# A change to a kernel

A Trainium2 kernel in raw Bass. Each change is traced through the code before it is run; then its result is given, and at the end why.

## The inputs

From the reference program:

~~~python
D_MODEL = 1024
BATCH = 1
SEQ = 512
DEPTH = 2
DEC_BATCH = 8
DEC_SEQ = 1
PAST_LEN = 4096
PAGE_SIZE = 128
N_EVEN = (DEPTH + 1) // 2
N_ODD = DEPTH // 2
CHUNK = 64
CONV_W = 4
EPS = 1e-6
DN_HEADS = 4
DN_DK = 128
DN_DV = 128
DN_QK = DN_HEADS * DN_DK
DN_V = DN_HEADS * DN_DV
DN_CONV_DIM = 2 * DN_QK + DN_V
SSM_HEADS = 8
SSM_P = 64
SSM_INNER = SSM_HEADS * SSM_P
SSM_GROUPS = 2
SSM_N = 128
SSM_CONV_DIM = SSM_INNER + 2 * SSM_GROUPS * SSM_N
MIX_EVEN = DN_V + SSM_INNER
IN_EVEN = DN_CONV_DIM + 2 * DN_HEADS + DN_V + SSM_INNER + SSM_CONV_DIM + SSM_HEADS
GLA_HEADS = 4
GLA_DK = 128
GLA_DV = 256
GLA_K = GLA_HEADS * GLA_DK
GLA_V = GLA_HEADS * GLA_DV
GLA_LR = 16
GLA_NORMALIZER = 16.0
IN_ODD = 2 * GLA_K + 2 * GLA_V + GLA_LR
PEER_HEADS = 8
PEER_DQ = 256
PEER_NKEYS = 128
PEER_TOPK = 16
PEER_N = PEER_NKEYS * PEER_NKEYS
PEER_BLOCK = 256
kernel_name = "hybrid_gdn_ssd_gla_peer_step"
~~~

The reference program's inputs, by name, type and shape:

~~~text
x_prompt: float32 [1, 512, 1024]
x_sample: float32 [8, 1, 1024]
state_dn_conv: float32 [1, 8, 3, 1536]
state_dn: float32 [1, 8, 4, 128, 128]
state_ssm_conv: float32 [1, 8, 3, 1024]
state_ssm: float32 [1, 8, 8, 64, 128]
state_gla: float32 [1, 8, 4, 128, 256]
ln_mix: float32 [2, 1024]
ln_ffn: float32 [2, 1024]
ln_final: float32 [1024]
w_in_even: float32 [1, 1024, 3600]
w_out_even: float32 [1, 1024, 1024]
dn_conv_w: float32 [1, 4, 1536]
dn_a_log: float32 [1, 4]
dn_dt_bias: float32 [1, 4]
dn_norm_w: float32 [1, 128]
ssm_conv_w: float32 [1, 4, 1024]
ssm_conv_b: float32 [1, 1024]
ssm_a_log: float32 [1, 8]
ssm_dt_bias: float32 [1, 8]
ssm_d: float32 [1, 8]
ssm_norm_w: float32 [1, 512]
w_in_odd: float32 [1, 1024, 3088]
gla_w_gate2: float32 [1, 16, 512]
gla_b_gate: float32 [1, 512]
gla_norm_w: float32 [1, 256]
w_out_odd: float32 [1, 1024, 1024]
peer_w_q: float32 [2, 1024, 2048]
peer_keys1: float32 [2, 8, 128, 128]
peer_keys2: float32 [2, 8, 128, 128]
peer_u: float32 [2, 16384, 1024]
peer_v: float32 [2, 16384, 1024]
~~~

## The kernel

This version passes the check below. Parts that the changes do not touch are left out, as marked.

~~~python
import concourse.bass as bass
from concourse import mybir
from contextlib import ExitStack
P = 128
D = 1024
KD = D // P
NP_TOK = 512
NS_TOK = 8
T = NP_TOK + NS_TOK
TH = T // 2
GROUPS = NP_TOK // P
EPS = 1e-6
NKEY = 128
TOPK = 16
PH = 8
TILE = 104
# ... lines 17 to 22 stand in the diff
WSLOTS = 4
GEMMS = [("even_in", 28), ("even_out", 8), ("query0", 16), ("odd_in", 24), ("odd_out", 8), ("query1", 16)]
BLOCKS = dict(GEMMS)
BASE = {name: sum(b for _, b in GEMMS[:k]) for k, (name, _) in enumerate(GEMMS)}
NBLOCKS = sum(BLOCKS.values())
# ... lines 28 to 35 left out
def build_program(nc, io):
# ... lines 37 to 40 left out
    X = mybir.AxisListType.X
    ds = bass.ds
    with ExitStack() as ctx:
# ... lines 44 to 46 left out
        def sem(name):
            if name not in sems:
                sems[name] = ctx.enter_context(nc.semaphore(name))
            return sems[name]
        xT = sb("xT", [P, KD, T])
        h_at = nc.sbuf_base
        hT = sb("hT", [P, KD, T])
# ... lines 54 to 68 left out
        arena = sb("arena", [P, ARENA])
        assert nc.sbuf_base == arena_at + 4 * ARENA
        ps = ctx.enter_context(nc.psum_tensor("ps", [P, 8, 512], f32))
        ident = masks[:, IDENT, :]
# ... lines 73 to 83 left out
            def take(self, *shape, dt=f32):
                n = 1
                for x in shape:
                    n *= x
                words = n // 2 if dt == f16 else n
                v = arena[:, self.at:self.at + words]
                self.at += words
                assert self.at <= self.end, (self.at, self.end)
                if dt != f32:
                    v = v.bitcast(dt)
                if len(shape) == 2:
                    v = v.rearrange("p (a b) -> p a b", a=shape[0])
                if len(shape) == 3:
                    v = v.rearrange("p (a b c) -> p a b c", a=shape[0], b=shape[1])
                return v
# ... lines 99 to 170 left out
        ulo = Region(pr.at).take_r("u_lo", 2, JG * KD, P)
        uring = pr.take(2, JG * KD, P)
# ... lines 173 to 176 left out
        stage = [pr.take(NKEY, TILE) for _ in range(2)]
        h0 = pr.at
        hot_i = pr.take(3, GT, NKEY)
        hot_j = pr.take(3, GT, NKEY)
# ... lines 181 to 184 left out
        ex = Region(r0 + NKEY * TILE, h0)
        hhi = ex.take_r("h_hi", KD, T)
        uhi = ex.take_r("u_hi", 2, JG * KD, P)
        vlo = Region(ex.at).take_r("v_lo", 2, JG, D)
        vring = ex.take(2, JG, D)
        ex = Region(r0, r0 + NKEY * TILE)
        vhi = ex.take_r("v_hi", 2, JG, D)
        gring = ex.take(2, NT * JG, TILE).rearrange("p s (n j) t -> p s n j t", j=JG)
        ex = Region(h0)
        alo = Region(ex.at).take_r("a_lo", 2, JG, T)
        hlo = at_byte("h_lo", h_at, KD, T)
        aring = ex.take(2, JG, T)
        ahi = ex.take_r("a_hi", 2, JG, T)
        tk = Region(r0)
        query = tk.take(2 * PH, T)
        score = tk.take(2 * PH, NKEY)
        cand = tk.take(PH, TOPK * TOPK)
        eq = tk.take(PH * TOPK, TOPK)
        topv = tk.take(2 * PH, TOPK)
        topi = tk.take(2 * PH, TOPK, dt=u32)
        topf = tk.take(2 * PH, TOPK)
        keys = tk.take(2 * PH, NKEY)
        bests = tk.take(PH, TOPK)
# ... lines 208 to 214 stand in the diff
        @block.sync
        def _(sp):
            n = 0
            for dst, src in ((masks[:, :, :], io["masks"]), (xT[:, :, :], io["xT"]), (ln[:, :, :], io["ln"]),
                             (conv_w[:, :, :], io["conv_w"]), (conv_b[:, :], io["conv_b"]),
                             (small_w[:, :, :], io["small_w"]), (glr_w[:, :, :], io["glr_w"]),
                             (head_w[:, :], io["head_w"]), (gate2[:, :], io["gate2"]),
                             (small_b[:, :], io["small_b"].to_broadcast([P, 16])),
                             (a_log[:, :], io["a_log"].to_broadcast([P, 12]))):
                sp.dma_start(dst, src).then_inc(sem("params"), 16)
                n += 1
            assert n == NLOADS
            def load_block(i, u, base):
                sp.dma_start(wring[:, u, :, :].rearrange("p k c -> p (k c)"),
                             io["weights"][ds(WSLOTS * i + (base + u), 1)].rearrange("a p c -> (a p) c"))\
                    .then_inc(sem(f"w_loaded{u}"), 16)
            def stream(name):
                base = BASE[name]
                if base == 0:
                    for u in range(WSLOTS):
                        load_block(0, u, 0)
                with sp.Fori(int(base == 0), BLOCKS[name] // WSLOTS) as i:
                    for u in range(WSLOTS):
# ... lines 238 to 247 stand in the diff
                def store_gates(n, slot):
                    sp.wait_ge(sem("gate_free"), n * GS + (L * NT * GS + GS + 3))
                    sp.dma_start(io["gates"][:, ds(n, 1)].rearrange("p a j t -> p (a j t)"),
                                 stage[slot].rearrange("p j t -> p (j t)")).then_inc(sem(f"stored{slot}"), 16)
# ... lines 252 to 277 stand in the diff
            experts(0)
            stream("odd_in")
            stream("odd_out")
# ... lines 281 to 283 left out
        def _(pool):
            pool.iota(iota[:, :], pattern=[[1, NKEY]], base=0, channel_multiplier=0,
                      allow_small_or_imprecise_dtypes=True).then_inc(sem("iota_ready"), 1)
            pool.dma_start(buf_c, io["conv_buf"]).then_inc(sem("buf_loaded"), 16)
            pool.wait_ge(sem("conv_done"), 21)
            pool.dma_start(io["o_conv_s"], new_c).then_inc(sem("stored"), 16)
            pool.dma_start(io["o_conv_p"], tail_c).then_inc(sem("stored"), 16)
            with pool.Fori(0, GROUPS) as g:
# ... lines 292 to 296 left out
            pool.dma_start(io["o_dn"][:, 0, :], s_dn.rearrange("p h d -> p (h d)")).then_inc(sem("stored"), 16)
            pool.dma_start(io["o_ssm"][:, 0, :], s_ssm).then_inc(sem("stored"), 16)
            pool.dma_start(sm_dn.rearrange("p a d -> p (a d)"), io["s_dn"]).then_inc(sem("even_states"), 16)
            pool.dma_start(sm_ssm.rearrange("p a d -> p (a d)"), io["s_ssm"]).then_inc(sem("even_states"), 16)
            pool.wait_ge(sem("even_sample"), 1)
            pool.dma_start(io["o_dn"][:, 1:9, :], sm_dn.rearrange("p (b h) d -> p b (h d)", b=NS_TOK))\
                .then_inc(sem("even_stored"), 16)
            pool.dma_start(io["o_ssm"][:, 1:9, :], sm_ssm).then_inc(sem("even_stored"), 16)
# ... lines 305 to 310 stand in the diff
                    pool.tensor_tensor(hot, hot, gT[:, ds(n * GT, GT)].rearrange("p (t a) -> p t a", a=1)
                                       .to_broadcast([P, GT, NKEY]), ALU.mult).then_inc(sem("hot_j_ready"), 1)
                with pool.Fori(0, NT) as n:
                    with pool.Fori(0, GS // GTURN) as i:
# ... lines 315 to 325 stand in the diff
            pool.dma_start(sm_gla.rearrange("p a d -> p (a d)"), io["s_gla"]).then_inc(sem("odd_states"), 16)
            pool.wait_ge(sem("odd_group"), GROUPS + 1)
            pool.dma_start(io["o_gla"][:, 0, :], s_gla.rearrange("p h d -> p (h d)")).then_inc(sem("odd_stored"), 16)
            pool.wait_ge(sem("odd_sample"), 1)
            pool.dma_start(io["o_gla"][:, 1:9, :], sm_gla.rearrange("p (b h) d -> p b (h d)", b=NS_TOK))\
# ... lines 331 to 333 left out
            pool.dma_start(io["o_y"], hT[:, :, :]).then_inc(sem("stored"), 16)
# ... lines 335 to 338 left out
        def _(pe):
            def mm(out, lhsT, rhs, start=True, stop=True):
                return pe.matmul(out, lhsT, rhs, start=start, stop=stop)
            def norm(k):
                pe.wait_ge(sem("squares_ready"), k + 1)
                for h in range(2):
                    for c in range(KD):
                        last = mm(ps[:, h, 0:TH], ones, nsq[:, c, h * TH:(h + 1) * TH], c == 0, c == KD - 1)
                last.then_inc(sem("ssq_ready"), 1)
            def gemm(name):
                base = BASE[name]
                with pe.Fori(0, BLOCKS[name] // WSLOTS) as i:
                    for u in range(WSLOTS):
                        pe.wait_ge(sem(f"w_loaded{u}"), i * 16 + 16 * (base // WSLOTS + 1))
                        pe.wait_ge(sem("gemm_free"), WSLOTS * i + (base + u + 1))
# ... lines 354 to 358 left out
            def root_sums(count, nblocks, per):
                pe.wait_ge(sem("sq4_ready"), count)
# ... lines 361 to 371 left out
            pe.wait_ge(sem("gemm_free"), BASE["even_out"] + 2)
# ... lines 373 to 461 left out
            for b in range(NS_TOK):
                for h in range(4):
                    last = mm(ps[:, b, h * P:(h + 1) * P], sm_r[:, h, b:b + 1].to_broadcast([P, P]), ident)
# ... lines 465 to 472 left out
            for b in range(NS_TOK):
                for k in range(4):
                    last = mm(ps[:, b, k * P:(k + 1) * P], sm_xd[:, k, b:b + 1].to_broadcast([P, P]), ident)
# ... lines 476 to 483 left out
            root_sums(4, 4, 2)
            pe.wait_ge(sem("mix_ready"), 1)
            gemm("even_out")
# ... lines 487 to 506 stand in the diff
                pe.wait_ge(sem("hot_j_ready"), k)
                pe.wait_ge(sem("gate_free"), k)
                for t in range(GT):
# ... lines 510 to 512 left out
            def experts(L):
                with pe.Fori(0, NT) as n:
                    with pe.Fori(0, GS // GTURN) as i:
# ... lines 516 to 518 left out
                def product(bank, w, w_hi, x, x_hi, first, final):
                    for h in range(2):
                        cols = slice(h * TH, (h + 1) * TH)
                        mm(ps[:, bank + h, 0:TH], w_hi, x[:, cols], first, False)
                        mm(ps[:, bank + h, 0:TH], w_hi, x_hi[:, cols], False, False)
                    for h in range(2):
                        cols = slice(h * TH, (h + 1) * TH)
# ... lines 526 to 565 stand in the diff
            pe.wait_ge(sem("h_ready"), 3)
            gemm("odd_in")
            pe.wait_ge(sem("gemm_free"), BASE["odd_out"] + 2)
            for h in range(2):
                for c in range(KD):
                    last = mm(ps[0:16, h, 0:TH], glr_w[:, c, :], hT[:, c, h * TH:(h + 1) * TH], c == 0, c == KD - 1)
# ... lines 572 to 579 left out
            with pe.Fori(0, GROUPS) as g:
# ... lines 581 to 586 left out
                for b in range(8):
                    last = pe.transpose(ps[:, 2 + b // 4, (b % 4) * P:(b % 4 + 1) * P], o_sl[:, 8 + b, :], ident)
# ... lines 589 to 592 left out
                for h in range(4):
                    last = pe.transpose(ps[:, 4, h * P:(h + 1) * P], kc[:, h, :], ident)
# ... lines 595 to 636 left out
        def _(act):
            def f(out, in_, func, **k):
                return act.activation(out, in_, func, **k)
# ... lines 640 to 645 left out
            def copies(name, dst):
                base = BASE[name]
                with act.Fori(0, BLOCKS[name] // WSLOTS) as i:
                    for u in range(WSLOTS):
                        act.wait_ge(sem("gemm_done"), WSLOTS * i + (base + u + 1))
                        f(dst[:, ds(WSLOTS * i + u, 1), :].rearrange("p a (b t) -> p (a b) t", b=2),
                          both(2 * (u % 2)), ACT.Copy).then_inc(sem("gemm_free"), 1)
# ... lines 653 to 658 stand in the diff
            norm(0)
            copies("even_in", proj)
            act.wait_ge(sem("gates_abs"), 1)
            f(g_abs, g_abs, ACT.Exp, scale=-1.0).then_inc(sem("act_gates"), 1)
            act.wait_ge(sem("act_gates"), 1)
            f(g_abs, g_abs, ACT.Ln, bias=eps[:, 2:3]).then_inc(sem("act_gates"), 1)
            f(neg_a, a_log[:, :], ACT.Exp).then_inc(sem("act_gates"), 1)
# ... lines 666 to 670 left out
            for r in range(2):
# ... lines 672 to 675 left out
                f(sq4.rearrange("p a (b t) -> p (a b) t", b=2), ps[:, :, 0:TH], ACT.Sqrt,
                  scale=(float(P), 1.0)[r], bias=eps[:, 1 - r:2 - r]).then_inc(sem("roots4_ready"), 1)
            with act.Fori(0, GROUPS) as g:
# ... lines 679 to 681 left out
                f(w_sl, conv[:, :, ds(g * P, P)], ACT.Copy).then_inc(sem("w_cut"), 1)
                at("dec_ready")
                f(dec, dec, ACT.Exp).then_inc(sem("dec_exp"), 1)
                f(egc, gct, ACT.Exp)
                f(erow, ps[:, 0:3, :].rearrange("p b (h i) -> p (b h) i", h=4), ACT.Exp).then_inc(sem("erow_ready"), 1)
                for l in range(1, LEVELS):
                    at("vt_mm", LEVELS - 1, l)
                    f(vt, bank4(6), ACT.Copy).then_inc(sem("vt_ready"), 1)
                at("wt_mm")
                f(wt, bank4(5), ACT.Copy, scale=-1.0).then_inc(sem("wt_ready"), 1)
                at("vn_mm")
                f(vn, bank4(6), ACT.Copy).then_inc(sem("vn_ready"), 1)
            act.wait_ge(sem("even_group"), GROUPS + 1)
            f(sm_val[0:NS_TOK, 0:12], g12[0:NS_TOK, 4, :], ACT.Exp).then_inc(sem("sm_exp"), 1)
            act.wait_ge(sem("even_sample"), 1)
            f(sq4, hT[:, 0:4, :], ACT.Square).then_inc(sem("sq4_ready"), 1)
            act.wait_ge(sem("sums4_ready"), 3)
            f(sq4.rearrange("p a (b t) -> p (a b) t", b=2), ps[:, :, 0:TH], ACT.Sqrt,
              scale=1.0 / P, bias=eps[:, 0:1]).then_inc(sem("roots4_ready"), 1)
            act.wait_ge(sem("ssm_gated"), 1)
            f(sq4, hT[:, 4:8, :], ACT.Square).then_inc(sem("sq4_ready"), 1)
            act.wait_ge(sem("sums4_ready"), 4)
            f(sq4[:, 0:2, :].rearrange("p a (b t) -> p (a b) t", b=2), ps[:, 0:4, 0:TH], ACT.Sqrt,
              scale=1.0 / 256, bias=eps[:, 0:1]).then_inc(sem("roots4_ready"), 1)
# ... lines 706 to 720 stand in the diff
                      ps[:, 2 * pair(s):2 * pair(s) + 2, :].rearrange("p b (t j) -> p j b t", j=NKEY), ACT.Copy)\
                        .then_inc(sem("gate_free"), 1)
                def tile(n, slot, stored):
                    act.wait_ge(sem(f"stored{slot}"), stored)
                    with act.Fori(0, GS // GTURN) as i:
                        for s in range(GTURN):
                            step(n, slot, GTURN * i + s, s)
                    step(n, slot, GS - 1, GTURN)
                with act.Fori(0, NT // 2) as i:
                    tile(2 * i, 0, 16 * i + 16 * (L * (NT // 2 + 1) + 1))
# ... lines 731 to 753 stand in the diff
                cut_u(0, 0)
                cut_u(1, 0)
                gelu(0, 0)
# ... lines 757 to 768 stand in the diff
            norm(2)
            copies("odd_in", oproj)
            act.wait_ge(sem("glr_mm"), 1)
            f(split(glrT[0:16]), both(0, 16), ACT.Copy).then_inc(sem("glr_ready"), 1)
            act.wait_ge(sem("gk_abs"), 1)
            f(gk2, gk2, ACT.Exp, scale=-1.0).then_inc(sem("act_gk"), 1)
            f(sm_a2, sm_a2, ACT.Exp, scale=-1.0).then_inc(sem("act_gk"), 1)
# ... lines 776 to 779 left out
            f(sm_a, sm_a, ACT.Exp, scale=1.0 / 16).then_inc(sem("sm_alpha"), 1)
            f(oproj[:, 16:24, :], oproj[:, 16:24, :], ACT.Silu).then_inc(sem("gates_silu"), 1)
            with act.Fori(0, GROUPS) as g:
# ... lines 783 to 785 left out
                f(gk_sl, gk[:, ds(g, 1), :].rearrange("p a b -> p (a b)"), ACT.Copy)
                f(o_sl, oproj[:, 0:16, ds(g * P, P)], ACT.Copy).then_inc(sem("odd_cut"), 1)
                at("v_mm")
                f(vtok, ps[:, 2:4, :].rearrange("p b (v i) -> p (b v) i", v=4), ACT.Copy).then_inc(sem("vtok_ready"), 1)
                at("dm_ready")
                f(e_q, dm, ACT.Exp)
                f(e_k, dm, ACT.Exp, scale=-1.0)
                f(e_b, bt, ACT.Exp)
                f(dl, dl, ACT.Exp).then_inc(sem("exps_ready"), 1)
            act.wait_ge(sem("odd_sample"), 1)
            f(o_sq, hT[:, :, :], ACT.Square).then_inc(sem("sq4_ready"), 1)
            act.wait_ge(sem("sums4_ready"), 5)
            f(o_r.rearrange("p a (b t) -> p (a b) t", b=2), ps[:, :, 0:TH], ACT.Sqrt,
# ... lines 799 to 803 left out
        def _(dve):
            tt, stt, tsc, cp = dve.tensor_tensor, dve.scalar_tensor_tensor, dve.tensor_scalar, dve.tensor_copy
            SUB, ADD, MUL = ALU.subtract, ALU.add, ALU.mult
            def signal(name):
                dve.drain()
                dve.sem_inc(sem(name), 1)
# ... lines 810 to 816 left out
            def residual(name):
                base = BASE[name]
                with dve.Fori(0, BLOCKS[name] // WSLOTS) as i:
                    for u in range(WSLOTS):
                        dve.wait_ge(sem("gemm_done"), WSLOTS * i + (base + u + 1))
                        x = xT[:, ds(WSLOTS * i + u, 1), :].rearrange("p a (b t) -> p (a b) t", b=2)
                        tt(x, both(2 * (u % 2)), x, ADD).then_inc(sem("gemm_free"), 1)
# ... lines 824 to 830 left out
            with dve.Fori(0, 20) as n:
                dve.wait_ge(sem("gemm_free"), n + 3)
# ... lines 833 to 842 left out
                dve.sem_inc(sem("conv_done"), 1)
# ... lines 844 to 885 left out
            with dve.Fori(0, GROUPS) as g:
# ... lines 887 to 916 left out
                tt(pmat, mask4(IDENT), pmat, SUB).then_inc(sem("p0_ready"), 1)
# ... lines 918 to 955 left out
                dve.sem_inc(sem("even_group"), 1)
# ... lines 957 to 1018 left out
            def top16(L, n, src, vals, idx, count):
                for k in range(count):
                    dve.max(vals(k)[:, 0:8], src(k))
                dve.drain()
                for k in range(count):
                    dve.max_index(idx(k)[:, 0:8], vals(k)[:, 0:8], src(k))
                dve.drain()
                for k in range(count):
                    dve.match_replace(out=src(k), in_to_replace=vals(k)[:, 0:8], in_values=src(k), imm_value=-3e38)
                dve.drain()
                for k in range(count):
                    dve.max(vals(k)[:, 8:16], src(k))
                dve.drain()
                for k in range(count):
                    dve.max_index(idx(k)[:, 8:16], vals(k)[:, 8:16], src(k))
                dve.drain()
            def peer(L):
                norm(2 * L + 1)
                R = slice(0, TILE)
                dve.wait_ge(sem("iota_ready"), 1)
                dve.wait_ge(sem("keys_loaded"), 16 * (L + 1))
                signal("topk_free")
                with dve.Fori(0, NT) as n:
                    dve.wait_ge(sem("score_ready"), n + (L * NT + 1))
                    cp(iota16, iota[:, 0:TOPK])
                    top16(L, n, lambda k: score[R, k, :], lambda k: topv[R, k, :], lambda k: topi[R, k, :], 2 * PH)
                    dve.sem_inc(sem("topk_free"), 1)
                    cp(topf[R], topi[R])
                    for h in range(PH):
                        tt(cand[R, h, :].rearrange("p (a b) -> p a b", a=TOPK),
                           topv[R, 2 * h, :].rearrange("p (a b) -> p a b", b=1).to_broadcast([TILE, TOPK, TOPK]),
# ... lines 1050 to 1064 stand in the diff
                        cp(posf[R], posu[R])
                        dve.drain()
                        tt(eq[R], posf[R].rearrange("p h (k a) -> p (h k) a", a=1).to_broadcast([TILE, PH * TOPK, TOPK]),
                           iota16[R].rearrange("p (k a) -> p k a", k=1).to_broadcast([TILE, PH * TOPK, TOPK]), ALU.is_equal)
                        dve.drain()
                        for h in range(PH):
                            e = eq[R, h * TOPK:(h + 1) * TOPK, :]
                            tt(e, e, topf[R, 2 * h + side:2 * h + side + 1, :].to_broadcast([TILE, TOPK, TOPK]), MUL)
# ... lines 1073 to 1078 stand in the diff
                    cp(idx1T[:, cols], ps[:, 4, 0:TILE])
                    cp(idx2T[:, cols], ps[:, 4, TILE:2 * TILE])
                    cp(gT[:, cols], ps[:, 4, 2 * TILE:3 * TILE])
                    dve.drain()
                def step(n, s):
                    dve.wait_ge(sem("gate_mm"), n + (L * NT * GS + 1))
                    at = ds(n * GT, GT)
                    def hot(idx):
                        return (iota[:, :].rearrange("p (a i) -> p a i", a=1).to_broadcast([P, GT, NKEY]),
                                idx[:, at].rearrange("p (t a) -> p t a", a=1).to_broadcast([P, GT, NKEY]), ALU.is_equal)
                    tt(hot_j[:, hot_slot(s)], *hot(idx2T)).then_inc(sem("hot_eq_ready"), 1)
                    tt(hot_i[:, hot_slot(s)], *hot(idx1T)).then_inc(sem("hot_i_ready"), 1)
                with dve.Fori(0, NT) as n:
                    with dve.Fori(0, GS // GTURN) as i:
# ... lines 1093 to 1102 stand in the diff
                    dve.wait_ge(sem("ahi_ready"), m * (2 * JG) + (slot * JG + L * NKEY + j + 1))
                    tt(alo[:, slot, j, :], aring[:, slot, j, :], ahi[:, slot, j, :].bitcast(f32), SUB).then_inc(sem("act_ready"), 1)
# ... lines 1105 to 1118 stand in the diff
                        if nxt is not None and c < JG:
                            rest_a(nxt, nxt_m, c)
                        if new_m is not None and JG <= c < JG + UCUT:
                            rest_u(slot, new_m, c - JG)
                    dve.drain()
                dve.wait_ge(sem("hhi_ready"), L + 1)
                tt(hlo[:, :, :], hT[:, :, :], hhi[:, :, :].bitcast(f32), SUB).then_inc(sem("h_split"), 1)
                for slot in range(2):
                    for k in range(UCUT):
                        rest_u(slot, 0, k)
# ... lines 1129 to 1138 stand in the diff
            peer(0)
            norm(2)
            dve.wait_ge(sem("odd_loads"), 16)
            dve.wait_ge(sem("gk_sample_mm"), 1)
            tt(gk, ps[:, 4:8, :], gbias.rearrange("p (a c) -> p a c", a=1).to_broadcast([P, GROUPS, 512]), ADD)
            tt(sm_a, ps[:, 2, 0:32].rearrange("p (h b) -> p h b", h=4),
               head_w[:, 11:15].rearrange("p (h b) -> p h b", b=1).to_broadcast([P, 4, NS_TOK]), ADD)
# ... lines 1146 to 1152 left out
            tt(sm_a, sm_a, sm_a2, SUB).then_inc(sem("sm_gk"), 1)
            tt(gk, gk, gk2, SUB)
# ... lines 1155 to 1158 left out
            dve.sem_inc(sem("s_ready"), 1)
# ... lines 1160 to 1162 left out
            with dve.Fori(0, GROUPS) as g:
# ... lines 1164 to 1170 left out
                tt(chunks(dl), b16[:, :, GC - 1:GC].to_broadcast([P, 16, GC]), b16, SUB).then_inc(sem("dm_ready"), 1)
# ... lines 1172 to 1193 left out
                dve.sem_inc(sem("odd_group"), 1)
# ... lines 1195 to 1210 left out
            dve.sem_inc(sem("gla_states_new"), 1)
# ... lines 1212 to 1226 left out
INPUTS = dict(
# ... lines 1228 to 1232 left out
OUTPUTS = dict(
# ... lines 1234 to 1243 left out
    return np.ascontiguousarray(np.stack(m, axis=1).astype(np.float32))
def kernel(**inp):
# ... lines 1246 to 1248 left out
    A = {k: np.asarray(v) for k, v in inp.items()}
# ... lines 1250 to 1254 left out
    def cols(v):
        return v.reshape(-1, P).T
    we, wo = A["w_in_even"][0], A["w_in_odd"][0]
    qkv, a_in, b_in, gate, z, xbc, dt_in = np.split(we, [1536, 1540, 1544, 2056, 2568, 3592], axis=1)
# ... lines 1259 to 1261 left out
    keys = [np.stack([A["peer_keys1"][l], A["peer_keys2"][l]], axis=1).reshape(16, NKEY, P).transpose(2, 0, 1)
            for l in range(2)]
    conv_buf = np.concatenate([A["state_dn_conv"][0], A["state_ssm_conv"][0]], axis=2)
    ins = dict(
# ... lines 1266 to 1271 left out
        small_w=rows(np.concatenate([a_in, dt_in, b_in], axis=1)),
        glr_w=rows(glr),
        head_w=np.concatenate([cols(A["dn_norm_w"][0]), cols(A["ssm_norm_w"][0]),
                               cols(np.repeat(A["ssm_d"][0], 64)), cols(A["gla_norm_w"][0]),
                               cols(A["gla_b_gate"][0]), zero((P, 1), np.float32)], axis=1),
# ... lines 1277 to 1284 left out
        keys0=keys[0], keys1=keys[1],
        weights=np.concatenate([blocks(np.concatenate([qkv, xbc, gate, z], axis=1)), blocks(A["w_out_even"][0]),
                                blocks(A["peer_w_q"][0]), blocks(np.concatenate([qk, v_in, og], axis=1)),
                                blocks(A["w_out_odd"][0]), blocks(A["peer_w_q"][1])], axis=0),
    )
    for l in range(2):
        u = A["peer_u"][l].reshape(NKEY, NG, JG, KD, P)
        ins[f"u{l}"] = u.transpose(1, 4, 2, 3, 0).reshape(NG, P, JG * D)
        v = A["peer_v"][l].reshape(NKEY, NG, JG, D)
        ins[f"v{l}"] = v.transpose(1, 0, 2, 3).reshape(NG, P, JG * D)
# ... lines 1295 to 1297 left out
    io = {k: nc.dram_tensor("in_" + k, s, f32, kind="ExternalInput").ap() for k, s in INPUTS.items()}
    for k, s in INPUTS.items():
        assert ins[k].shape == s and ins[k].dtype == np.float32, (k, ins[k].shape, s)
    io.update({k: nc.dram_tensor("out_" + k, s, f32, kind="ExternalOutput").ap() for k, s in OUTPUTS.items()})
# ... lines 1302 to 1307 stand in the diff
    tail = r["out_o_conv_p"].transpose(1, 2, 0).reshape(1, 1, 3, 2560)
    new = r["out_o_conv_s"].transpose(3, 1, 2, 0).reshape(1, NS_TOK, 3, 2560)
    dn = r["out_o_dn"].reshape(P, 9, 4, P).transpose(1, 2, 0, 3)[None]
# ... lines 1311 to 1315 left out
~~~

## The check

Each version is built for the chip and then run in the instruction-level simulator with its race detector on. The run must end, and the outputs must be finite and agree with the reference within bounds. A version can fail by a data race, a semaphore race, a deadlock, NaN or inf, wrong values, a read of memory that it has not written, or a refusal by the build. The simulator fills memory that was never written with NaN and refuses most reads of bytes that still belong to an earlier tile.

## Change 1, to the kernel above

~~~diff
--- before.py
+++ after.py
@@ -17,6 +17,10 @@
 NT = T // TILE
 JG = 2
 NG = NKEY // JG
+AT = 4
+AG = AT * NT
+NN = NG - AG
+VSLOT = (0, 2, 1, 3)
 GT = 8
 GS = TILE // GT
 GTURN = 6
@@ -208,7 +212,11 @@
         bestj = tk.take(PH, TOPK, dt=u32)
         posu = tk.take(PH, TOPK, dt=u32)
         posf = tk.take(PH, TOPK)
+        diff = tk.take(PH, TOPK)
+        query_tile = tk.take(2 * PH, TILE)
         res = tk.take(3, P)
+        ahead = tk.take(2, JG, T)
+        assert tk.at <= h0
         ssum = tk.take(PH)
         iota16 = tk.take(TOPK)
         block = ctx.enter_context(nc.Block())
@@ -238,10 +246,12 @@
                         sp.wait_ge(sem("gemm_done"), WSLOTS * i + (base + u - WSLOTS + 1))
                         load_block(i, u, base)
             def experts(L):
-                def load(what, ring, slot, g):
+                def load(what, ring, slot, g, place=None):
                     sp.dma_start(ring[:, slot].rearrange("p a b -> p (a b)"),
                                  io[what][L][ds(g, 1)].rearrange("a p c -> (a p) c"))\
-                        .then_inc(sem(f"{what}_loaded{slot}"), 16)
+                        .then_inc(sem(f"{what}_loaded{slot if place is None else place}"), 16)
+                def load_v(place, g):
+                    load("v", vring if place < 2 else uring, place % 2, g, place)
                 def load_gates(slot, g):
                     sp.dma_start(gring[:, slot],
                                  io["gates"][:, :, ds(g * JG, JG), :]).then_inc(sem(f"g_loaded{slot}"), 16)
@@ -252,26 +262,52 @@
                 sp.wait_ge(sem("h_ready"), 2 * L + 2)
                 for slot in range(2):
                     load("u", uring, slot, slot)
+                with sp.Fori(0, AG // 2) as m:
+                    for slot in range(2):
+                        sp.wait_ge(sem("half_done"), m * (4 * JG) + (2 * JG * (slot + 1) + 2 * L * AG * JG))
+                        load("u", uring, slot, 2 * m + (slot + 2))
+                        sp.wait_ge(sem("half_free"), m * (4 * JG) + (2 * JG * (slot + 1) + 2 * L * AG * JG + 2))
+                        sp.dma_start(io["ahead"][ds(2 * m + slot, 1)].rearrange("a p c -> (a p) c"),
+                                     ahead[:, slot].rearrange("p j t -> p (j t)")).then_inc(sem(f"put{slot}"), 16)
                 with sp.Fori(0, NT // 2) as i:
                     store_gates(2 * i, 0)
                     store_gates(2 * i + 1, 1)
                 store_gates(NT - 1, 0)
                 sp.wait_ge(sem("stored1"), 16 * (NT // 2) * (L + 1) + 16)
                 for slot in range(2):
-                    load("v", vring, slot, slot)
+                    load_v(slot, AG + slot)
                 sp.wait_ge(sem("stored0"), 16 * (NT // 2 + 1) * (L + 1) + 16)
                 for slot in range(2):
-                    load_gates(slot, slot)
-                with sp.Fori(1, NG // 2) as m:
+                    load_gates(slot, AG + slot)
+                with sp.Fori(1, NN // 2) as m:
                     for slot in range(2):
-                        sp.wait_ge(sem("pre_done"), m * (2 * JG) + (JG * (slot - 1) + L * NKEY))
-                        load("u", uring, slot, 2 * m + slot)
+                        sp.wait_ge(sem("pre_done"), m * (2 * JG) + (JG * (slot - 1) + L * NN * JG))
+                        load("u", uring, slot, 2 * m + (slot + AG))
                         sp.wait_ge(sem("gated"), m * (2 * JG) + (JG * (slot - 1) + L * NKEY))
-                        load_gates(slot, 2 * m + slot)
+                        load_gates(slot, 2 * m + (slot + AG))
                         sp.wait_ge(sem("y_done"), m * (2 * KD) + (KD * (slot - 1) + L * KD * NG))
-                        load("v", vring, slot, 2 * m + slot)
+                        load_v(slot, 2 * m + (slot + AG))
+                for slot in range(2):
+                    sp.wait_ge(sem(f"put{slot}"), 16 * (AG // 2) * (L + 1) + 16)
+                def load_ahead(slot, g, vs):
+                    sp.wait_ge(sem("gated"), g * JG + (L * NKEY + (NN - 1) * JG))
+                    load_gates(slot, g)
+                    sp.wait_ge(sem("y_done"), g * KD + (L * KD * NG + (NN - 1) * KD))
+                    sp.dma_start(aring[:, slot].rearrange("p j t -> p (j t)"),
+                                 io["ahead"][ds(g, 1)].rearrange("a p c -> (a p) c"))\
+                        .then_inc(sem(f"a_loaded{slot}"), 16)
+                    for k, place in vs:
+                        load_v(place, g + k)
+                load_ahead(0, 0, ((0, VSLOT[0]), (1, VSLOT[1])))
+                load_ahead(1, 1, ((1, VSLOT[2]), (2, VSLOT[3])))
+                with sp.Fori(0, AG // 4 - 1) as m:
+                    for k in range(4):
+                        load_ahead(k % 2, 4 * m + (k + 2), ((2, VSLOT[k]),))
+                for k in range(2):
+                    load_ahead(k, AG - 2 + k, ())
             for slot in range(2):
                 sp.sem_inc(sem(f"stored{slot}"), 16)
+                sp.sem_inc(sem(f"put{slot}"), 16)
             stream("even_in")
             stream("even_out")
             stream("query0")
@@ -305,6 +341,10 @@
             def peer(L):
                 pool.wait_ge(sem("h_ready"), 2 * L + 2)
                 pool.dma_start(keys, io["keys"][L]).then_inc(sem("keys_loaded"), 16)
+                pool.wait_ge(sem("gemm_free"), BASE[f"query{L}"] + BLOCKS[f"query{L}"] + 2)
+                with pool.Fori(0, NT) as n:
+                    pool.wait_ge(sem("score_mm"), n + (L * NT + 1))
+                    pool.tensor_copy(query_tile, query[:, :, ds(n * TILE, TILE)]).then_inc(sem("query_ready"), 1)
                 def step(n, s):
                     pool.wait_ge(sem("hot_eq_ready"), n + (L * NT * GS + 1))
                     hot = hot_j[:, hot_slot(s)]
@@ -315,11 +355,18 @@
                         for s in range(GTURN):
                             step(n * GS + i * GTURN + s, s)
                     step(n * GS + (GS - 1), GTURN)
-                with pool.Fori(0, NG // 2) as m:
+                def rest_v(place, t):
+                    pool.wait_ge(sem("vhi_ready"), t + (L * NG + 1))
+                    hi, lo, full = (uhi, ulo, uring) if place >= 2 else (vhi, vlo, vring)
+                    k = place % 2
+                    pool.tensor_tensor(lo[:, k], full[:, k], hi[:, k].bitcast(f32),
+                                       ALU.subtract).then_inc(sem("v_ready"), 1)
+                with pool.Fori(0, NN // 2) as m:
                     for slot in range(2):
-                        pool.wait_ge(sem("vhi_ready"), 2 * m + (L * NG + slot + 1))
-                        pool.tensor_tensor(vlo[:, slot], vring[:, slot], vhi[:, slot].bitcast(f32),
-                                           ALU.subtract).then_inc(sem("v_ready"), 1)
+                        rest_v(slot, 2 * m + slot)
+                with pool.Fori(0, AG // 4) as m:
+                    for k in range(4):
+                        rest_v(VSLOT[k], 4 * m + (k + NN))
             peer(0)
             pool.wait_ge(sem("h_ready"), 3)
             pool.dma_start(gbias, io["gbias"].to_broadcast([P, 512])).then_inc(sem("odd_loads"), 16)
@@ -487,20 +534,35 @@
             def retrieval(L):
                 pe.wait_ge(sem("gemm_free"), BASE[f"query{L}"] + BLOCKS[f"query{L}"] + 2)
                 pe.wait_ge(sem("keys_loaded"), 16 * (L + 1))
-                for n in range(NT):
-                    pe.wait_ge(sem("score_free"), L * NT + n + 1)
+                def scores(n):
+                    pe.wait_ge(sem("query_ready"), n + (L * NT + 1))
+                    pe.wait_ge(sem("score_free"), n + (L * NT + 1))
                     for k in range(2 * PH):
                         last = mm(ps[0:TILE, k // 4, (k % 4) * P:(k % 4 + 1) * P],
-                                  query[:, k, n * TILE:(n + 1) * TILE], keys[:, k, :])
+                                  query_tile[:, k, :], keys[:, k, :])
                     last.then_inc(sem("score_mm"), 1)
-                    if n:
-                        chosen(L, n - 1)
-                chosen(L, NT - 1)
-            def chosen(L, n):
-                pe.wait_ge(sem("chosen"), L * NT + n + 1)
-                for k in range(3):
-                    last = pe.transpose(ps[:, 4, k * TILE:(k + 1) * TILE], res[0:TILE, k, :], ident[0:TILE, 0:TILE])
-                last.then_inc(sem("chosen_mm"), 1)
+                def pre_ahead(slot, m):
+                    pe.wait_ge(sem(f"u_loaded{slot}"), 16 * m + 16 * (L * NG // 2 + 1))
+                    for j in range(JG):
+                        for h in range(2):
+                            pe.wait_ge(sem("half_free"), m * (4 * JG) + (2 * JG * slot + 2 * L * AG * JG + 2 * j + h + 1))
+                            for c in range(KD):
+                                last = mm(ps[:, 5 + h, 0:TH], uring[:, slot, j * KD + c, :],
+                                          hT[:, c, h * TH:(h + 1) * TH], c == 0, c == KD - 1)
+                            last.then_inc(sem("half_done"), 1)
+                def tile(n):
+                    for k in range(AT):
+                        pre_ahead(k % 2, n * (AT // 2) + k // 2)
+                    pe.wait_ge(sem("chosen"), n + (L * NT + 1))
+                    for k in range(3):
+                        last = pe.transpose(ps[:, 4, k * TILE:(k + 1) * TILE], res[0:TILE, k, :], ident[0:TILE, 0:TILE])
+                    last.then_inc(sem("chosen_mm"), 1)
+                scores(0)
+                with pe.Fori(0, NT - 1) as n:
+                    scores(n + 1)
+                    tile(n)
+                tile(NT - 1)
+                pe.wait_ge(sem("half_free"), 2 * (L + 1) * AG * JG + 2)
             def step(n, s, L):
                 k = n + (L * NT * GS + 1)
                 pe.wait_ge(sem("hot_i_ready"), k)
@@ -526,40 +588,47 @@
                         last = mm(ps[:, bank + h, 0:TH], w, x_hi[:, cols], False, final)
                     return last
                 def pre(slot, m):
-                    pe.wait_ge(sem("u_ready"), 2 * m + (L * NG + slot + 1))
+                    pe.wait_ge(sem("u_ready"), 2 * m + (L * NN + slot + 1))
                     for j in range(JG):
-                        pe.wait_ge(sem("pre_free"), m * (2 * JG) + (slot * JG + L * NKEY + j + 1))
+                        pe.wait_ge(sem("pre_free"), m * (2 * JG) + (slot * JG + L * NN * JG + j + 1))
                         for c in range(KD):
                             last = product(2 * j, ulo[:, slot, j * KD + c, :], uhi[:, slot, j * KD + c, :],
                                            hlo[:, c, :], hhi[:, c, :], c == 0, c == KD - 1)
                         last.then_inc(sem("pre_done"), 1)
-                def out(slot, m):
-                    pe.wait_ge(sem("v_ready"), 2 * m + (L * NG + slot + 1))
-                    pe.wait_ge(sem("act_ready"), m * (2 * JG) + (slot * JG + L * NKEY + JG))
+                def out(slot, t, place):
+                    pe.wait_ge(sem("v_ready"), t + (L * NG + 1))
+                    pe.wait_ge(sem("act_ready"), t * JG + (L * NKEY + JG))
                     for c in range(KD):
-                        pe.wait_ge(sem("y_free"), m * (2 * KD) + (slot * KD + L * KD * NG + c + 1))
-                        cols = slice(c * P, (c + 1) * P)
+                        pe.wait_ge(sem("y_free"), t * KD + (L * KD * NG + c + 1))
                         for j in range(JG):
-                            last = product(4 + 2 * (c % 2), vlo[:, slot, j, cols], vhi[:, slot, j, cols],
-                                           alo[:, slot, j, :], ahi[:, slot, j, :], j == 0, j == JG - 1)
+                            if place < 2:
+                                lo, hi = (v[:, place, j, c * P:(c + 1) * P] for v in (vlo, vhi))
+                            else:
+                                lo, hi = (v[:, place - 2, j * KD + c, :] for v in (ulo, uhi))
+                            last = product(4 + 2 * (c % 2), lo, hi, alo[:, slot, j, :], ahi[:, slot, j, :],
+                                           j == 0, j == JG - 1)
                         last.then_inc(sem("y_done"), 1)
                 pe.wait_ge(sem("gate_free"), (L + 1) * NT * GS + 3)
                 pe.wait_ge(sem("h_split"), L + 1)
                 pre(0, 0)
-                with pe.Fori(0, NG // 2 - 1) as m:
+                with pe.Fori(0, NN // 2 - 1) as m:
                     pre(1, m)
-                    out(0, m)
+                    out(0, 2 * m, 0)
                     pre(0, m + 1)
-                    out(1, m)
-                pre(1, NG // 2 - 1)
-                out(0, NG // 2 - 1)
-                out(1, NG // 2 - 1)
+                    out(1, 2 * m + 1, 1)
+                pre(1, NN // 2 - 1)
+                out(0, NN - 2, 0)
+                out(1, NN - 1, 1)
+                with pe.Fori(0, AG // 4) as m:
+                    for k in range(4):
+                        out(k % 2, 4 * m + (k + NN), VSLOT[k])
             def peer(L):
                 norm(2 * L + 1)
                 pe.wait_ge(sem("h_ready"), 2 * L + 2)
                 gemm(f"query{L}")
                 retrieval(L)
                 experts(L)
+            pe.sem_inc(sem("score_mm"), 1)
             pe.sem_inc(sem("gate_mm"), 2)
             peer(0)
             norm(2)
@@ -653,6 +722,7 @@
             act.wait_ge(sem("params"), 16 * NLOADS)
             act.wait_ge(sem("eps_ready"), 1)
             act.sem_inc(sem("gemm_free"), 2)
+            act.sem_inc(sem("half_free"), 2)
             act.sem_inc(sem("gate_free"), 3)
             act.sem_inc(sem("pre_free"), 2)
             act.sem_inc(sem("score_free"), 1)
@@ -706,15 +776,35 @@
             def peer(L):
                 norm(2 * L + 1)
                 copies(f"query{L}", query)
-                with act.Fori(0, NT) as n:
-                    act.wait_ge(sem("score_mm"), n + (L * NT + 1))
+                def scores(n):
+                    act.wait_ge(sem("score_mm"), n + (L * NT + 2))
                     act.wait_ge(sem("topk_free"), n + (L * NT + 1))
                     f(score[0:TILE].rearrange("p (b k) i -> p b (k i)", b=4), ps[0:TILE, 0:4, :], ACT.Copy)\
                         .then_inc(sem("score_ready"), 1)
                     act.wait_ge(sem("score_ready"), n + (L * NT + 1))
                     act.sem_inc(sem("score_free"), 1)
+                def best(n):
                     act.wait_ge(sem("best_diff"), n + (L * NT + 1))
-                    f(bests[0:TILE], posf[0:TILE], ACT.Exp).then_inc(sem("best_exp"), 1)
+                    f(diff[0:TILE], diff[0:TILE], ACT.Exp).then_inc(sem("best_exp"), 1)
+                def gelu_ahead(slot, m):
+                    act.wait_ge(sem(f"put{slot}"), 16 * m + 16 * (L * AG // 2 + 1))
+                    for k in range(2 * JG):
+                        act.wait_ge(sem("half_done"), m * (4 * JG) + (2 * JG * slot + 2 * L * AG * JG + k + 1))
+                        f(ahead[:, slot, k // 2, (k % 2) * TH:(k % 2 + 1) * TH], ps[:, 5 + k % 2, 0:TH],
+                          ACT.Gelu_apprx_tanh).then_inc(sem("half_free"), 1)
+                def tile_ahead(n, more=True):
+                    for k in range(AT):
+                        gelu_ahead(k % 2, n * (AT // 2) + k // 2)
+                        if k == 1 and more:
+                            scores(n + 1)
+                        if k == 2:
+                            best(n)
+                scores(0)
+                with act.Fori(0, NT - 1) as n:
+                    tile_ahead(n)
+                tile_ahead(NT - 1, False)
+                for slot in range(2):
+                    act.wait_ge(sem(f"put{slot}"), 16 * (AG // 2) * (L + 1) + 16)
                 def step(tile, slot, k, s):
                     act.wait_ge(sem("gate_mm"), tile * GS + k + (L * NT * GS + 3))
                     f(stage[slot][:, :, ds(k * GT, GT)].rearrange("p j (b t) -> p j b t", b=2),
@@ -731,23 +821,25 @@
                     tile(2 * i + 1, 1, 16 * i + 16 * (L * (NT // 2) + 1))
                 tile(NT - 1, 0, 16 * (NT // 2) + 16 * (L * (NT // 2 + 1) + 1))
                 def cut_u(slot, m):
-                    act.wait_ge(sem(f"u_loaded{slot}"), 16 * m + 16 * (L * NG // 2 + 1))
+                    act.wait_ge(sem(f"u_loaded{slot}"), 16 * m + 16 * (L * NG // 2 + AG // 2 + 1))
                     f(uhi[:, slot], uring[:, slot], ACT.Copy).then_inc(sem("uhi_ready"), 1)
-                def cut_v(slot, m):
-                    act.wait_ge(sem(f"v_loaded{slot}"), 16 * m + 16 * (L * NG // 2 + 1))
-                    f(vhi[:, slot], vring[:, slot], ACT.Copy).then_inc(sem("vhi_ready"), 1)
+                def cut_v(place, count):
+                    before = L * (NN // 2 + AG // 4 if place < 2 else AG // 4)
+                    act.wait_ge(sem(f"v_loaded{place}"), 16 * count + 16 * (before + 1))
+                    hi, full = (uhi, uring) if place >= 2 else (vhi, vring)
+                    f(hi[:, place % 2], full[:, place % 2], ACT.Copy).then_inc(sem("vhi_ready"), 1)
                 def gelu(slot, m):
                     for j in range(JG):
-                        act.wait_ge(sem("pre_done"), m * (2 * JG) + (slot * JG + L * NKEY + j + 1))
+                        act.wait_ge(sem("pre_done"), m * (2 * JG) + (slot * JG + L * NN * JG + j + 1))
                         f(split(aring[:, slot, j, :]), both(2 * j), ACT.Gelu_apprx_tanh).then_inc(sem("pre_free"), 1)
-                def cut_a(slot, m):
+                def cut_a(slot, t):
                     for j in range(JG):
-                        act.wait_ge(sem("gated"), m * (2 * JG) + (slot * JG + L * NKEY + j + 1))
+                        act.wait_ge(sem("gated"), t * JG + (L * NKEY + j + 1))
                         f(ahi[:, slot, j, :], aring[:, slot, j, :], ACT.Copy).then_inc(sem("ahi_ready"), 1)
                 def group(slot, m):
                     act.wait_ge(sem("y_free"), m * (2 * KD) + (slot * KD + (L * NG - 1) * KD + 2))
                     gelu(slot, m)
-                    cut_a(slot, m)
+                    cut_a(slot, 2 * m + slot)
                     cut_v(slot, m)
                 act.wait_ge(sem("stored1"), 16 * (NT // 2) * (L + 1) + 16)
                 f(hhi[:, :, :], hT[:, :, :], ACT.Copy).then_inc(sem("hhi_ready"), 1)
@@ -757,12 +849,24 @@
                 act.wait_ge(sem("stored0"), 16 * (NT // 2 + 1) * (L + 1) + 16)
                 cut_a(0, 0)
                 cut_v(0, 0)
-                with act.Fori(0, NG // 2 - 1) as m:
+                with act.Fori(0, NN // 2 - 1) as m:
                     group(1, m)
                     cut_u(0, m + 1)
                     group(0, m + 1)
                     cut_u(1, m + 1)
-                group(1, NG // 2 - 1)
+                group(1, NN // 2 - 1)
+                def v_count(place, m):
+                    return m + (NN // 2 if place < 2 else 0)
+                cut_v(VSLOT[0], v_count(VSLOT[0], 0))
+                with act.Fori(0, AG // 4 - 1) as m:
+                    for k in range(4):
+                        cut_a(k % 2, 4 * m + (k + NN))
+                        after = VSLOT[(k + 1) % 4]
+                        cut_v(after, v_count(after, m + (k + 1) // 4))
+                for k in range(4):
+                    cut_a(k % 2, NG - 4 + k)
+                    if k < 3:
+                        cut_v(VSLOT[k + 1], v_count(VSLOT[k + 1], AG // 4 - 1))
             act.wait_ge(sem("even_stored"), 32)
             act.wait_ge(sem("stored"), 64)
             peer(0)
@@ -1050,15 +1154,8 @@
                            topv[R, 2 * h + 1, :].rearrange("p (a b) -> p a b", a=1).to_broadcast([TILE, TOPK, TOPK]), ADD)
                     dve.drain()
                     top16(L, n, lambda k: cand[R, k, :], lambda k: bests[R, k, :], lambda k: bestj[R, k, :], PH)
-                    tt(posf[R], bests[R], bests[R, :, 0:1].to_broadcast([TILE, PH, TOPK]), SUB)\
+                    tt(diff[R], bests[R], bests[R, :, 0:1].to_broadcast([TILE, PH, TOPK]), SUB)\
                         .then_inc(sem("best_diff"), 1)
-                    dve.wait_ge(sem("best_exp"), n + (L * NT + 1))
-                    dve.reduce_sum(ssum[R], bests[R], axis=X)
-                    dve.drain()
-                    dve.reciprocal(ssum[R], ssum[R])
-                    dve.drain()
-                    tt(res[R, 2, :].rearrange("p (h k) -> p h k", h=PH), bests[R],
-                       ssum[R].rearrange("p (h a) -> p h a", a=1).to_broadcast([TILE, PH, TOPK]), MUL)
                     for side, (op, by) in enumerate(((ALU.logical_shift_right, 4), (ALU.bitwise_and, 15))):
                         tsc(posu[R], bestj[R], by, None, op)
                         dve.drain()
@@ -1073,6 +1170,14 @@
                         dve.drain()
                         dve.reduce_sum(res[R, side, :], eq[R], axis=X)
                         dve.drain()
+                    dve.wait_ge(sem("best_exp"), n + (L * NT + 1))
+                    dve.reduce_sum(ssum[R], diff[R], axis=X)
+                    dve.drain()
+                    dve.reciprocal(ssum[R], ssum[R])
+                    dve.drain()
+                    tt(res[R, 2, :].rearrange("p (h k) -> p h k", h=PH), diff[R],
+                       ssum[R].rearrange("p (h a) -> p h a", a=1).to_broadcast([TILE, PH, TOPK]), MUL)
+                    dve.drain()
                     dve.sem_inc(sem("chosen"), 1)
                     dve.wait_ge(sem("chosen_mm"), n + (L * NT + 1))
                     cols = ds(n * TILE, TILE)
@@ -1093,10 +1198,13 @@
                         for s in range(GTURN):
                             step(n * GS + i * GTURN + s, s)
                     step(n * GS + (GS - 1), GTURN)
-                def gate(slot, m):
+                def gate(slot, m, ahead=False):
                     dve.wait_ge(sem(f"g_loaded{slot}"), 16 * m + 16 * (L * NG // 2 + 1))
+                    if ahead:
+                        dve.wait_ge(sem(f"a_loaded{slot}"), 16 * m + 16 * ((L * AG - NN) // 2 + 1))
                     for j in range(JG):
-                        dve.wait_ge(sem("pre_free"), m * (2 * JG) + (slot * JG + L * NKEY + j + 3))
+                        if not ahead:
+                            dve.wait_ge(sem("pre_free"), m * (2 * JG) + (slot * JG + L * NN * JG + j + 3))
                         a = aring[:, slot, j, :].rearrange("p (n t) -> p n t", n=NT)
                         tt(a, a, gring[:, slot, :, j, :], MUL).then_inc(sem("gated"), 1)
                 def rest_a(slot, m, j):
@@ -1105,14 +1213,14 @@
                 UCUT = 4
                 def rest_u(slot, m, k):
                     if k == 0:
-                        dve.wait_ge(sem("uhi_ready"), 2 * m + (L * NG + slot + 1))
+                        dve.wait_ge(sem("uhi_ready"), 2 * m + (L * NN + slot + 1))
                     blocks = slice(k * JG * KD // UCUT, (k + 1) * JG * KD // UCUT)
                     last = tt(ulo[:, slot, blocks, :], uring[:, slot, blocks, :], uhi[:, slot, blocks, :].bitcast(f32), SUB)
                     if k == UCUT - 1:
                         last.then_inc(sem("u_ready"), 1)
-                def turn(slot, m, nxt=None, nxt_m=None, new_m=None):
+                def turn(slot, m, nxt=None, nxt_m=None, new_m=None, ahead=False):
                     if nxt is not None:
-                        gate(nxt, nxt_m)
+                        gate(nxt, nxt_m, ahead)
                     for c in range(KD):
                         dve.wait_ge(sem("y_done"), m * (2 * KD) + (slot * KD + L * KD * NG + c + 1))
                         tt(split(xT[:, c, :]), both(4 + 2 * (c % 2)), split(xT[:, c, :]), ADD).then_inc(sem("y_free"), 1)
@@ -1129,10 +1237,15 @@
                 gate(0, 0)
                 for j in range(JG):
                     rest_a(0, 0, j)
-                with dve.Fori(0, NG // 2 - 1) as m:
+                with dve.Fori(0, NN // 2 - 1) as m:
                     turn(0, m, 1, m, m + 1)
                     turn(1, m, 0, m + 1, m + 1)
-                turn(0, NG // 2 - 1, 1, NG // 2 - 1)
+                turn(0, NN // 2 - 1, 1, NN // 2 - 1)
+                turn(1, NN // 2 - 1, 0, NN // 2, ahead=True)
+                with dve.Fori(NN // 2, NG // 2 - 1) as m:
+                    turn(0, m, 1, m, ahead=True)
+                    turn(1, m, 0, m + 1, ahead=True)
+                turn(0, NG // 2 - 1, 1, NG // 2 - 1, ahead=True)
                 turn(1, NG // 2 - 1)
                 signal("x_ready")
             dve.sem_inc(sem("y_free"), 2)
@@ -1302,6 +1415,7 @@
     for k in ("keys", "u", "v"):
         io[k] = [io[f"{k}0"], io[f"{k}1"]]
     io["gates"] = nc.dram_tensor("gates", (P, NT, NKEY, TILE), f32, kind="Internal").ap()
+    io["ahead"] = nc.dram_tensor("ahead", (AG, P, JG * T), f32, kind="Internal").ap()
     build_program(nc, io)
     r = run_bass_kernel_spmd(nc, [{"in_" + k: v for k, v in ins.items()}], core_ids=[0]).results[0]
     y = r["out_o_y"].transpose(2, 1, 0).reshape(T, D)
~~~

### Trace

1. The hunks in order.
   - Constants: AT=4, AG=20, NN=44, VSLOT. With T=520 and TILE=104: NT=5, JG=2, NG=64, GS=13.
   - `tk` gains `diff`, `query_tile`, `ahead`.
   - SP: `load` takes a place; there is an ahead loop (`half_done`, `half_free`, `put`), shifted group numbers, and a tail `load_ahead` (`a_loaded`, `aring`, `v_loaded0..3`).
   - Pool: copies to `query_tile` (`score_mm`, `query_ready`); `rest_v` by place.
   - PE: `scores`, `pre_ahead` on banks 5 and 6, `tile`; `pre` and `out` recounted; `score_mm` seeded with 1.
   - ACT: `half_free` seeded with 2; `scores` split from `best`; `gelu_ahead`; cuts by place and a tail.
   - DVE: softmax moved after the index work, through `diff`; `gate` and `turn` gain `ahead`.
   - Host: DRAM tensor `ahead`.

2. Space in `tk`, in words: query 8320; score, cand, eq and keys 2048 each; topv, topi and topf 256 each; bests, bestj, posu, posf and diff 128 each; query_tile 1664; res 384; ahead 2080. The total is 22048. The two `stage` tiles hold 26624, so the assert holds if `r0` is where they begin (that line is left out). `ahead` then lies in `stage[1]`. Could the gate stage overwrite it while it is being stored? ACT first waits `put{slot}` at `16 * (AG // 2) * (L + 1) + 16`, which is 176 for L=0: the seed plus ten stores. Closed.

3. Ahead pipeline. Let Q be the half index. PE waits `half_free` at Q+1; with the seed of 2 that is Q-1 finished gelus, so the gelu of half Q-2, on the same bank, is complete. ACT waits `half_done` at Q+1. For m=0, slot 1 the first Q is 4 and the wait 5; for m=9, slot 1 the last Q is 39 and the wait 40. Banks 5 and 6 are apart from scores (0 to 3) and the transposes (4). `ahead[slot]` is rewritten only after `put`: m=1 needs 32. Closed.

4. U loads. The start loads groups 0 and 1, and the ahead loop loads `2 * m + (slot + 2)`, 2 to 21. Groups 20 and 21 are main's first. `cut_u(slot,0)` waits 16*11, the eleventh load of that slot. Main adds 21 loads per slot: 1+10+21=32, which agrees with `L * NG // 2`. Closed.

5. Tail loads. `load_ahead(0,0)` waits `gated` 86 and `y_done` 344, so t=42, the last user of slot 0, is finished. It loads v group 0 to place 0 and group 1 to place 2, which is `uring` slot 0; the last `pre` there was t=42. `load_ahead(1,1)` waits 352, t=43, then fills places 1 and 3. In the loop, m=0,k=0 gives g=2: `y_done` 360 is t=44, which held place 0, and v group 4 goes there. The last trip, m=3,k=3, has g=17 and v group 19. Closed.

6. Tail consumers. `gate(0,22,ahead)` waits `a_loaded0` at 16*22+16*(-22+1)=16 for L=0, and at 16*(22-12+1)=176 for L=1, after ten earlier loads. `g_loaded0` needs 16*23: one start load, 21 in main, then this one. `cut_v(0,22)` needs the 23rd load of place 0. Place 2 starts at count 0. DVE reaches this gate only after adding all of t=42, and `load_ahead(0,0)` needs nothing of t=43, so no cycle appears. `ahi` is rewritten only after `gated`, which follows `a_loaded` and so `y_done` of t-2. Closed.

7. `query_tile`. Pool waits `score_mm` at n+5L+1. The seed lets n=0 through, and n=1 waits for PE's matmuls of tile 0. ACT's wait moved to n+5L+2 accordingly. PE waits `query_ready` n+5L+1. The copy is SBUF to SBUF on Pool, legal. Closed.

8. Softmax. `diff` is written by DVE, exponentiated in place by ACT after `best_diff`, and summed after `best_exp`. The index loop touches `posu`, `posf`, `eq` and `res`, not `diff`; drains precede `chosen`. Closed.

9. `score` buffer. ACT formerly ran, in one trip, the score copy and then the wait `best_diff`. Now `scores(n + 1)` is issued at k=1, ahead of `best(n)` at k=2. What keeps `scores(n+1)` from overwriting `score` while DVE's `top16` of tile n still reads it and alters it by `match_replace`? Only `act.wait_ge(sem("topk_free"), n + (L * NT + 1))` looks meant for it.

10. L=0 values. DVE does `signal("topk_free")` on entering `peer`, giving 1, and then `dve.sem_inc(sem("topk_free"), 1)` after each `top16` of scores. Tile 0 waits 1; tile 1 waits 2, after DVE's tile 0; tile 4 waits 5. The wait protects. After L=0 the value is 1+5=6.

11. L=1 values. `signal("topk_free")` stands in `peer(L)` with no condition, so it runs again: 7. ACT's tile 0 waits 6. Tile 1 waits 1+5+1=7, already true before DVE has finished `top16` of tile 0. Tile 2 waits 8, true after tile 0 only, though tile 1 is then the reader. The wait is one short throughout the second layer. It was harmless before, as `best_diff(n)` preceded the copy of n+1.

12. Does another path order them? Before `scores(1)` ACT passes gelu 0 and 1 (`half_done` from PE, `put` from SP) and `score_mm` 7. PE's `scores(1)` needs `query_ready` (Pool) and `score_free`, which ACT raises after its own copy of tile 0. PE's first wait on DVE here is `chosen`, in `tile(0)` after `pre_ahead`, and four groups of `pre_ahead` do not need it. SP waits on `half_done`, `half_free`. None carries DVE's progress through tile 0. `score` is a single buffer, so ACT's write of tile 1 and DVE's `dve.max`, `max_index` and `match_replace` on tile 0 are unordered. The Trainium skill's overview states that engines run in parallel and synchronise only through semaphores, so separate queues give no order.

13. Could this be a hang or a semaphore ambiguity instead? All increments of `topk_free` come from DVE in one sequence, and the low wait cannot block. The conflict is on the bytes of `score[0:104]`.

14. Weighing. The space, the ahead pipeline, the tail loads and their counts close. The fault is the second layer's early score copy: the repeated signal leaves `topk_free` one too high and the reordering removed the `best_diff` wait that covered it. Layer 0 should run clean; in layer 1 the detector should report ACT's write of `score` against DVE's accesses. Wrong values could follow but would come later.

Verdict before the run: it fails with a data race (chance of passing: 4 in 100).

### Result

The version failed with a data race.

~~~text
RaceCondition: Single-core race (core 0)
WRITE(arena) without proper synchronization with prior op READ(arena) which is DVE instruction #2544, but this WRITE is only synchronized with DVE instructions through #2478.
Prior Instruction I-9953 : DVE MaxIndex out=[dt.uint32@arena_set+19864:[[38224, 104], [1, 8]]] in=[dt.float32@arena_set+19608:[[38224, 104], [1, 8]], dt.float32@arena_set+13456:[[38224, 104], [1, 128]]] 
Current Instruction I-7773 : ACT Activation wait:S[topk_free]>=R[Activation_tmp_7770] out=[dt.float32@arena_set+13456:[[38224, 104], [1, 2048]]] in=[dt.float32@ps_set:[[4096, 104], [1, 2048]], 0, 1, 0] func=ActivationFunctionType.Copy  update:S[score_ready]++1
~~~

## Trying a fix

Step 11 found it: I-7773 is ACT's looped `scores` copy, writing score at 13456; I-9953 is DVE's second `max_index`, k=0, in tile 0. DVE #2478 precedes the loop, matching layer 1's signal: ACT's wait of 7 omits that extra increment, so its base must be `L * (NT + 1)`.

~~~diff
--- before.py
+++ after.py
@@ -779,5 +779,5 @@
                 def scores(n):
                     act.wait_ge(sem("score_mm"), n + (L * NT + 2))
-                    act.wait_ge(sem("topk_free"), n + (L * NT + 1))
+                    act.wait_ge(sem("topk_free"), n + (L * (NT + 1) + 1))
                     f(score[0:TILE].rearrange("p (b k) i -> p b (k i)", b=4), ps[0:TILE, 0:4, :], ACT.Copy)\
                         .then_inc(sem("score_ready"), 1)
~~~

Layer 0 keeps waits 1 to 5. Layer 1 waits 7 to 11: tile 0 needs its own signal, and tile 1 needs the increment after `top16` of tile 0. That `top16` needs neither `best_exp` of its tile nor the next scores, so no cycle arises. Space is unchanged. The remaining risk is a later fault in layer 1 or the tail that this race hid; the printed counts there agree. Chance of passing: 85 in 100.

The patched version passed the check.

The run confirms that, once the extra signal of each layer is counted, no other printed count fails the check; it was not run on a chip. The patch cures the fault and keeps `scores(n + 1)` ahead of `best(n)`. Another place, not run, is to put `best(n)` first again, which gives up that reordering. The link to "DVE #2478" assumes that drains, waits and `sem_inc` carry no number.

## Why change 1 failed

The deciding rule comes from the Trainium skill's overview: engines run in parallel and only semaphores order them. Before the change, ACT waited `best_diff` of tile n, which DVE raises after both of that tile's `top16` passes, before it copied tile n+1. That wait covered a `topk_free` count that was already short in the second layer. On the failing version a chip may overwrite scores that are still being ranked (not run).

The trace in hindsight. The verdict was right. Steps 9 to 11 decided it, and they hold.

Two numbers are false. Step 3, "the last Q is 39 and the wait 40": with `m * (4 * JG)`, m=9 and slot 1 give a wait of 72+4+4=80, so the last Q is 79; the bank argument stands. Step 12, "`score_mm` 7": for tile 1 of the second layer the wait is 1+5+2=8; the conclusion stands.

Step 2 leaned on the left-out `r0`; the version was built and run, so its assert held. The pass of the patched version bears out the ahead pipeline and the tail loads in the simulator. The trace named no second fault, and the run showed none.

To carry over. When an access is moved ahead of a wait it used to follow, recount the remaining semaphores over every layer, including increments made once per call, because the removed order may have hidden a wait whose count is too low.
